# A change to a kernel

A Trainium2 kernel in raw Bass. Each change is traced through the code before it is run; then its result is given, and at the end why.

## The inputs

From the reference program:

~~~python
D_MODEL = 1024
BATCH = 1
SEQ = 1024
DEPTH = 1
ATT_HEADS = 8
ATT_HEAD_DIM = 64
ATT_WIDTH = ATT_HEADS * ATT_HEAD_DIM
Q_BLOCK = 128
FORGET_BIAS_CENTER = 2.0
GM_GROUPS = 4
GM_GROUP_DIM = 128
GM_WIDTH = GM_GROUPS * GM_GROUP_DIM
GM_CHUNK = 128
PEER_HEADS = 8
PEER_KEY_DIM = 256
PEER_HALF = PEER_KEY_DIM // 2
N_KEYS = 128
N_EXPERTS = N_KEYS * N_KEYS
PEER_TOPK = 16
PEER_TOK_BLOCK = 128
IN_COLS = 3 * ATT_WIDTH + ATT_HEADS + 2 * GM_WIDTH + 2 * D_MODEL
SPLIT_POINTS = (ATT_WIDTH, 2 * ATT_WIDTH, 3 * ATT_WIDTH, 3 * ATT_WIDTH + ATT_HEADS,
                3 * ATT_WIDTH + ATT_HEADS + 2 * GM_WIDTH,
                3 * ATT_WIDTH + ATT_HEADS + 2 * GM_WIDTH + D_MODEL)
EPS = 1e-6
kernel_name = "fox_gmlp_peer_adaln_hybrid"
_drawn_inputs = setup_inputs
def setup_inputs(seed: int = 0) -> dict:
    key = jax.random.key(seed)
    ks = jax.random.split(key, 20)
    nrm = jax.random.normal
    L, D = DEPTH, D_MODEL
    return {
        "x": nrm(ks[0], (BATCH, SEQ, D), jnp.float32),
        "c": nrm(ks[1], (BATCH, D), jnp.float32),
        "w_mod": nrm(ks[2], (L, D, 6 * D), jnp.float32) * (0.5 * D ** -0.5),
        "b_mod": nrm(ks[3], (L, 6 * D), jnp.float32) * 0.02,
        "norm1_g": 1.0 + 0.05 * nrm(ks[4], (L, D), jnp.float32),
        "w_in": nrm(ks[5], (L, D, IN_COLS), jnp.float32) * D ** -0.5,
        "b_forget": FORGET_BIAS_CENTER + 0.5 * nrm(ks[6], (L, ATT_HEADS), jnp.float32),
        "ln_v_g": 1.0 + 0.05 * nrm(ks[7], (L, GM_WIDTH), jnp.float32),
        "w_spatial": nrm(ks[8], (L, GM_GROUPS, GM_CHUNK, GM_CHUNK), jnp.float32) * GM_CHUNK ** -0.5,
        "b_spatial": 1.0 + 0.1 * nrm(ks[9], (L, GM_GROUPS, GM_CHUNK), jnp.float32),
        "w_branch_a": nrm(ks[10], (L, ATT_WIDTH, D), jnp.float32) * ATT_WIDTH ** -0.5,
        "w_branch_b": nrm(ks[11], (L, GM_WIDTH, D), jnp.float32) * GM_WIDTH ** -0.5,
        "w_out": nrm(ks[12], (L, D, D), jnp.float32) * D ** -0.5,
        "norm2_g": 1.0 + 0.05 * nrm(ks[13], (L, D), jnp.float32),
        "w_query": nrm(ks[14], (L, D, PEER_HEADS * PEER_KEY_DIM), jnp.float32) * D ** -0.5,
        "sub_keys": nrm(ks[15], (L, PEER_HEADS, 2, N_KEYS, PEER_HALF), jnp.float32) * PEER_HALF ** -0.5,
        "expert_u": nrm(ks[16], (L, N_EXPERTS, D), jnp.float32) * D ** -0.5,
        "expert_v": nrm(ks[17], (L, N_EXPERTS, D), jnp.float32) * PEER_HEADS ** -0.5,
        "final_g": 1.0 + 0.05 * nrm(ks[18], (D,), jnp.float32),
    }
def setup_inputs(seed=0):
    import zlib
    import numpy as np
    out = dict(_drawn_inputs(seed))
    spreads = {}
    factors = {'b_mod': 3.358,
     'norm1_g': 4.522,
     'b_forget': 2.716,
     'ln_v_g': 8.0,
     'b_spatial': 4.318,
     'norm2_g': 14.066}
    for name, (base, spread) in spreads.items():
        noise = np.random.default_rng([zlib.crc32(name.encode()), seed]).standard_normal(out[name].shape)
        drawn = base * np.exp(spread * noise) if base else spread * noise
        out[name] = __import__('jax').numpy.asarray(drawn.astype(out[name].dtype))
    for name, factor in factors.items():
        out[name] = (out[name] * factor).astype(out[name].dtype)
    return out
~~~

## The kernel

This version passes the check below. Parts that the changes do not touch are left out, as marked.

~~~python
from contextlib import ExitStack
import concourse.bass as bass
from concourse import mybir
F32 = mybir.dt.float32
F32R = mybir.dt.float32r
BF16 = mybir.dt.bfloat16
F16 = mybir.dt.float16
U32 = mybir.dt.uint32
ALU = mybir.AluOpType
ACT = mybir.ActivationFunctionType
AX = mybir.AxisListType
P = 128
D = 1024
SEQ = 1024
KD = D // P
TT = SEQ // P
HALF = 512
NH, DH = 8, 64
# ... lines 19 to 21 left out
PH, TOPK, NKEYS = 8, 16, 128
# ... lines 23 to 25 left out
CW = 256
# ... lines 27 to 30 left out
GATHERED = 3
DENSE = SEQ - GATHERED * P
HD = DENSE // 2
NEG = -1e30
LOWEST = -3.0e38
# ... lines 36 to 39 left out
class Core:
    def __init__(self, nc, ctx):
# ... lines 42 to 44 left out
        self.psum = ctx.enter_context(nc.psum_tensor("psum", [P, 8, HALF], F32))
# ... lines 46 to 66 left out
    def keep(self, name, shape, dt=F32):
# ... lines 68 to 74 left out
    def at(self, name, kb, shape, dt=F32):
        return self.nc.alloc_sbuf_tensor_at(name, shape, dt, offset=BASE + int(kb * KB))
    def dram(self, name, shape, dt=F32):
        return self.nc.dram_tensor(name, shape, dt, kind="Internal").ap()
# ... lines 79 to 90 left out
class WeightRing:
    def __init__(self, core, tag, raw, hi, lo, cw=CW, free=4, lasting=False):
# ... lines 93 to 100 left out
    def load(self, sp, s, i, parts, ahead=False):
# ... lines 102 to 107 left out
    def split_hi(self, nc, act, s, i, unit, parts=1):
        act.wait_ge(self.loaded[s], (i + 1) * 16 * parts)
        act.wait_ge(self.products, unit + 1)
        nc.scalar.activation(self.halves[s].hi[:], self.raw[s][:], ACT.Copy).then_inc(self.hi_done[s], 1)
# ... lines 112 to 145 left out
class Norm:
    def __init__(self, core, tag, xs, kb_xn, kb_squares, kb_tmp, kb_sums):
# ... lines 148 to 151 left out
        self.ss_done, self.ms_done, self.root_done, self.xn_done, self.turned, self.affine, self.halved, self.saved = (
            core.sem(f"{tag}_{n}") for n in ("ss_done", "ms_done", "root_done", "xn_done", "turned", "affine", "halved", "saved"))
# ... lines 154 to 163 left out
    def scale(self, nc, dve):
        dve.wait_ge(self.ss_done, 1)
        nc.vector.tensor_scalar(self.ss[:], self.ss[:], 1.0 / D, EPS, ALU.mult, ALU.add).then_inc(self.ms_done, 1)
# ... lines 167 to 169 left out
        for t in range(TT):
            nc.vector.tensor_scalar(self.xn[:, t, :], self.xs[:, t, :], self.rstd[:, t:t + 1], None, ALU.mult).then_inc(self.xn_done, 1)
class Middle:
    U = 8
    NC = D // CW
    def __init__(self, nc, core, t, x, w_a, w_b, w_out, y, yb_hi, yb_lo, m, h2, x2_dram):
        self.nc, self.core, self.t = nc, core, t
# ... lines 177 to 180 left out
        places = ((136, 152), (128, 144), (0, 8), (16, 24))
        self.out_halves = [Halves(core, f"ro_w{c}", *places[c], [P, KD, CW]) for c in range(self.NC)]
        self.gate = [core.at(f"mg_gate{b}", 184 + 8 * b, [P, 2, SEQ]) for b in range(2)]
        self.part = [core.at(f"mg_part{k}", 160 + 2 * k, [P, HALF]) for k in range(4)]
# ... lines 185 to 197 left out
        self.x2_done, self.squared, self.averaged, self.rooted, self.xn_done, self.turned, self.affine, self.halved = (
            core.sem(f"ro_{n}") for n in ("x2_done", "squared", "averaged", "rooted", "xn_done", "turned", "affine", "halved"))
# ... lines 200 to 230 left out
    def sync(self, sp):
# ... lines 232 to 239 left out
        sp.dma_start(self.g1[:], self.t.gate_rows[0:1, :].to_broadcast([P, D])).then_inc(self.g_in, 16)
# ... lines 241 to 253 left out
    def split_hi(self, act, c):
# ... lines 255 to 257 left out
        self.nc.scalar.activation(self.halves[c % 2].hi[:], self.raw[c % 2][:], ACT.Copy).then_inc(self.hi_done, 1)
# ... lines 259 to 264 left out
    def split_out_hi(self, act, c):
        act.wait_ge(self.out_loaded[c % 2], (c // 2 + 1) * 16)
        act.wait_ge(self.products, self.U * (3 if c == 0 else 4))
        self.nc.scalar.activation(self.out_halves[c].hi[:], self.raw[c % 2][:], ACT.Copy).then_inc(self.out_hi, 1)
# ... lines 269 to 274 left out
    def scalar(self, act):
# ... lines 276 to 280 left out
        def affine(tile):
            act.wait_ge(self.turned, tile + 1)
# ... lines 283 to 301 left out
    def vector(self, dve):
        nc = self.nc
        for n in range(self.U * self.NC):
# ... lines 305 to 309 left out
            nc.vector.tensor_tensor(self.part[k + side][:], self.core.bank[j % 4], self.gate[b][:, side, to],
                                    ALU.mult).then_inc(self.evicted, 1)
            if side:
                dve.drain()
                nc.vector.tensor_tensor(self.part[k][:], self.part[k][:], self.part[k + 1][:], ALU.add).then_inc(self.gate_used, 1)
# ... lines 315 to 319 left out
        def add_up(tile):
            ps = self.core.psum[:, 2 * (tile % 2):2 * (tile % 2) + 2, :].rearrange("p b n -> p (b n)")
            dve.wait_ge(self.out_products, self.tile_end[tile])
            nc.vector.tensor_tensor(self.scaled[:], ps, self.g1[:], ALU.mult).then_inc(self.tile_read, 1)
            dve.drain()
            dve.wait_ge(self.x_in[tile % 3], (tile // 3 + 1) * 16)
            nc.vector.tensor_tensor(self.xs[tile % 3][:], self.xs[tile % 3][:], self.scaled[:], ALU.add).then_inc(self.x2_done, 1)
        def normed(tile):
            at = slice(tile, tile + 1)
            dve.wait_ge(self.squared, tile + 1)
            nc.vector.tensor_scalar(self.ss[:, at], self.ss[:, at], 1.0 / D, EPS, ALU.mult, ALU.add).then_inc(self.averaged, 1)
# ... lines 331 to 333 left out
            if tile >= 2:
                dve.wait_ge(self.turned, tile - 1)
            nc.vector.tensor_scalar(self.xn[tile % 2][:], self.xs[tile % 3][:], self.rstd[:, at], None, ALU.mult).then_inc(self.xn_done, 1)
# ... lines 337 to 350 left out
    def tensor(self, pe):
        nc = self.nc
        for n in range(self.U * self.NC):
            c, j = n // self.U, n % self.U
            b, half, side = j // 4, j // 2 % 2, j % 2
            tokens, w = slice(half * HALF, (half + 1) * HALF), self.halves[c % 2]
# ... lines 357 to 372 left out
        def turn(tile):
# ... lines 374 to 379 left out
            last.then_inc(self.turned, 1)
# ... lines 381 to 402 left out
def front(nc, core, t, x, c_in, b_mod, norm1_g, norm2_g, ln_v_g, b_forget, norm, ring, ring_g, w_in, w_mod, w_spatial, b_spatial,
# ... lines 404 to 432 left out
    turned, var_done, root_done, wt_done, vn_done, mixed, read = (
        core.sem(f"gm_{n}") for n in ("turned", "var_done", "root_done", "wt_done", "vn_done", "mixed", "read"))
# ... lines 435 to 456 left out
    scored, logits, shifted, exped, prob_turned, copied_a, copied_v, weighed, normed = (
        core.sem(f"at_{n}") for n in ("scored", "logits", "shifted", "exped", "turned", "copied_a", "copied_v",
# ... lines 459 to 473 left out
    with nc.Block() as block:
        @block.sync
        def _(sp):
# ... lines 477 to 493 left out
            sp.wait_ge(norm.turned, len(norm_units))
# ... lines 495 to 512 left out
            def load_head(hd):
                s = hd % 2
                wait(sp, scored, (hd - 1) * TT)
                for part in range(2):
                    rows_at = slice(part * DH, (part + 1) * DH)
                    sp.dma_start(q[s][rows_at, :].bitcast(F32), t.qk_dram[part, hd * DH:(hd + 1) * DH, :]).then_inc(q_in[s], 16)
# ... lines 519 to 521 left out
                sp.dma_start(decay[s][:], t.decay_dram[hd:hd + 1, :].to_broadcast([P, SEQ])).then_inc(decay_in[s], 16)
# ... lines 523 to 558 left out
        def _(dve):
# ... lines 560 to 601 left out
            def variances():
# ... lines 603 to 609 left out
                nc.vector.tensor_scalar(mv[:, :, 1], mv[:, :, 1], EPS, None, ALU.add).then_inc(var_done, 1)
                dve.wait_ge(turned, 1)
                nc.vector.tensor_tensor(ws_t[:], core.bank[4].rearrange("p (g t) -> p g t", g=GG),
                                        t.tri[:].unsqueeze(1).to_broadcast([P, GG, P]), ALU.mult).then_inc(wt_done, 1)
            def normed_gv():
# ... lines 615 to 617 left out
                for c in range(TT):
                    nc.vector.tensor_scalar(gv[:, c, :], gv[:, c, :], mv[:, c, 0:1], rstd[:, c:c + 1],
                                            ALU.subtract, ALU.mult).then_inc(vn_done, 1)
                dve.wait_ge(ring.evicted, first[F + 1] + ring.FREE)
                nc.vector.scalar_tensor_tensor(out=e[0:NH, :], in0=z[0:NH, :], scalar=-1.0, in1=z[0:NH, :],
                                               op0=ALU.mult, op1=ALU.min).then_inc(nz_done, 1)
            def decays():
# ... lines 625 to 631 left out
                nc.vector.tensor_scalar(e[0:NH, :], e[0:NH, :], -8.0, None, ALU.mult).then_inc(cum_done, 1)
            def gating(n):
# ... lines 634 to 638 left out
                nc.vector.scalar_tensor_tensor(
                    out=x, in0=core.bank[4 + n % 3].rearrange("p (c t) -> p c t", c=4), scalar=t.lnv[:, g:g + 1],
                    in1=bs[:, g, :].unsqueeze(1).to_broadcast([P, 4, P]), op0=ALU.mult, op1=ALU.add).then_inc(read, 1)
# ... lines 642 to 685 left out
            def shift(u):
# ... lines 687 to 699 left out
                nc.vector.tensor_scalar(neg[:, u % 4:u % 4 + 1], mx[:, u % 4:u % 4 + 1], -DH ** -0.5, None,
                                        ALU.mult).then_inc(shifted, 1)
# ... lines 702 to 709 left out
            def divide(u):
# ... lines 711 to 714 left out
                nc.vector.tensor_scalar(v[:, qt, hd * DH:(hd + 1) * DH], core.bank[6][:, (u % 2) * DH:(u % 2 + 1) * DH],
                                        inv[:, u % 4:u % 4 + 1], None, ALU.mult).then_inc(normed, 1)
# ... lines 717 to 734 left out
        def _(pe):
# ... lines 736 to 761 left out
            def turn(n):
# ... lines 763 to 769 left out
                last.then_inc(norm.turned, 1)
# ... lines 771 to 787 left out
            for n, (kind, col, c, per) in enumerate(slots):
# ... lines 789 to 802 left out
                if n == 0:
# ... lines 804 to 807 left out
                    last.then_inc(turned, 1)
# ... lines 809 to 815 left out
            def gate_half(step):
                n, unit, part = step // 4, step // 2, step % 2
# ... lines 818 to 893 left out
        def _(act):
# ... lines 895 to 915 left out
            for n, (k, half) in enumerate(norm_units):
                act.wait_ge(norm.turned, n + 1)
# ... lines 918 to 922 left out
            for n, (kind, col, c, per) in enumerate(slots):
# ... lines 924 to 928 left out
                for j in range(per):
# ... lines 930 to 932 left out
                    if kind == "gv":
                        ins = nc.scalar.activation(gv[:, j, c * CW:(c + 1) * CW], bank[:, 0:CW], ACT.Gelu_apprx_tanh)
                    elif kind == "v":
                        ins = nc.scalar.activation(v[:, j, c * CW:(c + 1) * CW], bank[:, 0:CW], ACT.Copy)
                    elif kind == "u":
                        ins = nc.scalar.activation(u_t[:, 2 * c + j % 2, (j // 2) * HALF:(j // 2 + 1) * HALF],
                                                   bank[:], ACT.Gelu_apprx_tanh)
                    elif kind == "f":
                        ins = nc.scalar.activation(z[0:NH, j * HALF:(j + 1) * HALF], bank[0:NH, :], ACT.Identity,
                                                   bias=t.b_forget[0:NH, 0:1])
                    else:
# ... lines 944 to 947 left out
                        nc.scalar.activation(staged_r[use % 2][:], bank[:], ACT.Copy).then_inc(qk_hi, 1)
                    if kind != "qk":
                        ins.then_inc(ring.evicted, 1)
# ... lines 951 to 973 left out
            def copy(u):
# ... lines 975 to 978 left out
                nc.scalar.activation(prob_t[u % 2][:, 0:n, :].rearrange("p k q -> p (k q)"), core.bank[4][:, 0:n * P],
                                     ACT.Copy).then_inc(copied_a, 1)
            act.wait_ge(gates_turned, 1)
            nc.scalar.activation(rows8[:], core.bank[4][0:KD, 0:2 * P].rearrange("k (g p) -> k g p", g=2),
                                 ACT.Copy).then_inc(rows_ready, 1)
# ... lines 984 to 994 left out
            for n in range(8):
                to = slice((n % 2) * HALF, (n % 2 + 1) * HALF)
# ... lines 997 to 999 left out
                nc.scalar.activation(y.hi[:, n // 2, to], core.bank[n % 4], ACT.Copy).then_inc(y_hi, 1)
# ... lines 1001 to 1004 left out
        def _(pool):
# ... lines 1006 to 1008 left out
            nc.gpsimd.iota(t.iota16[:], pattern=[[1, TOPK]], base=0, channel_multiplier=0,
# ... lines 1010 to 1017 left out
            for use in range(2 * QK_USES):
                c, j = use // 4, use % 4
                rows_at = slice(c * CW + (j % 2) * P, c * CW + (j % 2 + 1) * P)
# ... lines 1021 to 1030 left out
class Ahead:
    TAIL = 4
    BLOCKS = NKEYS // 8
    def __init__(self, nc, core, t, expert_u, h):
        self.nc, self.core, self.t, self.h = nc, core, t, h
        self.u_rows = expert_u[0].rearrange("(i j) d -> j i d", j=NKEYS)
# ... lines 1037 to 1039 left out
        self.turned, self.hi_out, self.left, self.lo_out, self.hidden, self.gelued = (
            core.sem(f"ah_{n}", True) for n in ("turned", "hi_out", "left", "lo_out", "hidden", "gelued"))
# ... lines 1042 to 1044 left out
    def ut(self, hh, m, q):
        return hh[:, 4 * q:4 * q + 4, DENSE + m * P:DENSE + (m + 1) * P]
    def load(self, sp, n, m):
        sp.wait_ge(self.turned, n * 2 + 2)
# ... lines 1049 to 1052 left out
    def turn(self, pe, n, m, pair):
        pe.wait_ge(self.un_in[m], pair * 16 + 16)
        for q in range(2):
            pe.wait_ge(self.lo_out, n * 2 + (q + 1))
            for k in range(4):
                kb = 4 * q + k
                last = self.nc.tensor.matmul(self.turn_bank[q][:, k * P:(k + 1) * P], self.un[m][:, kb * P:(kb + 1) * P], self.t.ident[:],
                                             start=k == 0, stop=k == 3, is_transpose=True, skip_group_check=True)
            last.then_inc(self.turned, 1)
    def leave(self, pe, n, m):
        for q in range(2):
            pe.wait_ge(self.hi_out, n * 2 + (q + 1))
            self.nc.tensor.matmul(self.turn_bank[q].rearrange("p (k n) -> p k n", k=4), self.t.minus[:], self.ut(self.h.hi, m, q),
                                  start=False, stop=True, skip_group_check=True).then_inc(self.left, 1)
    def hide(self, pe, n, m, half):
        pe.wait_ge(self.lo_out, n * 2 + 4)
        pe.wait_ge(self.gelued, n * 2 + (half + 1))
        at, to = slice(DENSE + m * P, DENSE + (m + 1) * P), slice(half * HD, (half + 1) * HD)
        ops = [(a[:, k, at], b[:, k, to]) for a, b in ((self.h.lo, self.h.hi), (self.h.hi, self.h.lo), (self.h.hi, self.h.hi)) for k in range(KD)]
        for i, (lhsT, rhs) in enumerate(ops):
            last = self.nc.tensor.matmul(self.hide_bank[half][:, 0:HD], lhsT, rhs, start=i == 0, stop=i == len(ops) - 1)
        last.then_inc(self.hidden, 1)
    def upper(self, act, n, m):
        for q in range(2):
            act.wait_ge(self.turned, n * 2 + (q + 5))
            act.wait_ge(self.hidden, n * 2 + 2)
            self.nc.scalar.activation(self.ut(self.h.hi, m, q), self.turn_bank[q].rearrange("p (k n) -> p k n", k=4),
                                      ACT.Copy).then_inc(self.hi_out, 1)
    def lower(self, act, n, m):
        for q in range(2):
            act.wait_ge(self.left, n * 2 + (q + 1))
            self.nc.scalar.activation(self.ut(self.h.lo, m, q), self.turn_bank[q].rearrange("p (k n) -> p k n", k=4),
                                      ACT.Copy).then_inc(self.lo_out, 1)
# ... lines 1086 to 1090 left out
    def prime_tensor(self, pe):
        pe.sem_inc(self.turned, 4)
# ... lines 1093 to 1096 left out
def retrieve(nc, core, t, ring, sk, sk_in, w_query, h, pick_i, pick_j, gate, ahead, h_rows):
    sk_t = core.at("rt_sk_t", 80, [P, 2 * PH, NKEYS])
    q = [core.at(f"rt_q{s}", 128 + 8 * s, [P, 2, SEQ]) for s in range(2)]
    sc = [core.at(f"rt_sc{s}", 144 + 8 * s, [P, TT, 2, NKEYS]) for s in range(2)]
    rest = core.at("rt_rest", 160, [P, TT, 2, NKEYS])
    NSUM = TOPK + 7 * 8 + 8
# ... lines 1103 to 1118 left out
    with nc.Block() as block:
# ... lines 1120 to 1135 left out
        def _(pool):
            pool.sem_inc(ring.lo_done[1], 1)
            ring.split_lo(nc.gpsimd, pool, 1, 0, U)
            def decode(h, s):
                pool.wait_ge(placed, h + 1)
                for p in range(2):
                    nc.gpsimd.tensor_tensor(hot[p][:], ab[s][:, p, :].unsqueeze(2).to_broadcast([P, TT * TOPK, TOPK]),
                                            t.iota16[:].unsqueeze(1).to_broadcast([P, TT * TOPK, TOPK]),
                                            ALU.subtract).then_inc(apart, 1)
                for p in range(2):
                    hot4 = hot[p][:].rearrange("p (t k) a -> p t k a", t=TT)
                    pool.wait_ge(hot_done, h * 2 + (p + 1))
                    nc.gpsimd.tensor_tensor(hot4, hot4, top_f[s][:, :, p, :].unsqueeze(2).to_broadcast([P, TT, TOPK, TOPK]),
                                            ALU.mult).then_inc(picked, 1)
# ... lines 1150 to 1156 left out
        def _(pe):
# ... lines 1158 to 1178 left out
            for n in range(2 * GATHERED):
                tile, k0 = DENSE // P + n // 2, (n % 2) * 4
# ... lines 1181 to 1184 left out
                for k in range(4):
                    for a, hh in enumerate((h.lo, h.hi)):
# ... lines 1187 to 1199 left out
        def _(act):
# ... lines 1201 to 1204 left out
            nc.scalar.activation(t.minus[:], t.ident[:], ACT.Copy, scale=-1.0)
            for n in range(4):
                act.wait_ge(sk_turned, n + 1)
                nc.scalar.activation(sk_t[:, 4 * n:4 * n + 4, :].rearrange("d a k -> d (a k)"), core.bank[4 + n],
                                     ACT.Copy).then_inc(sc_copied, 1)
# ... lines 1210 to 1219 left out
            def chunk(i, s, first=False, last=False):
                if not last:
                    ring.split_hi(nc, act, 1 - s, i + s, i * 2 * U + (s + 1) * U)
                for half in range(2):
                    for j in range(2 * half, 2 * half + 2):
                        act.wait_ge(ring.products, ring.produced(i * 2 * U + (s * U + j)))
                        nc.scalar.activation(q[s][:, j % 2, half * HALF:(half + 1) * HALF], core.bank[j], ACT.Copy)
# ... lines 1227 to 1230 left out
                    for m in range(2 * half, 2 * half + 2):
                        act.wait_ge(scored, i * 8 + (s * 4 + m + 1))
                        nc.scalar.activation(sc[s][:, 2 * m:2 * m + 2, :, :].rearrange("p t q k -> p (t q k)"), core.bank[4 + m],
                                             ACT.Copy).then_inc(sc_copied, 1)
# ... lines 1235 to 1247 left out
            for n in range(2 * GATHERED):
                act.wait_ge(h_turned, n + 1)
                nc.scalar.activation(h_rows[:, n // 2, (n % 2) * HALF:(n % 2 + 1) * HALF], core.bank[4 + n % 4], ACT.Copy).then_inc(h_copied, 1)
# ... lines 1251 to 1264 left out
        def _(dve):
            def top16(values, rest, top, top_i, then=None):
# ... lines 1267 to 1269 left out
                for r in range(len(values)):
                    nc.vector.max_index(top_i[r][:, 0:8], top[r][:, 0:8], values[r])
                    ins = nc.vector.match_replace(rest[r], top[r][:, 0:8], values[r], LOWEST)
                if then is not None:
                    ins.then_inc(then, 1)
# ... lines 1275 to 1280 left out
            def search(h, s, parts=1):
                for part in range(parts):
                    dve.wait_ge(sc_copied, h * 4 + (4 + 4 // parts * (part + 1)))
                    if part == 0:
                        nc.vector.memset(einv[:], 0.0)
                    rows = [(tt, p) for tt in range(TT // parts * part, TT // parts * (part + 1)) for p in range(2)]
                    top16([sc[s][:, tt, p, :] for tt, p in rows], [rest[:, tt, p, :] for tt, p in rows],
                          [top[:, tt, p, :] for tt, p in rows], [top_i[:, tt, p, :] for tt, p in rows],
                          searched if part == parts - 1 else None)
                    dve.drain()
            def combine(s):
                nc.vector.tensor_copy(top_f[s][:], top_i[:])
                a, b = top[:, :, 0, :], top[:, :, 1, :]
                nc.vector.tensor_tensor(sums[:, :, 0:TOPK], b, a[:, :, 0:1].to_broadcast([P, TT, TOPK]), ALU.add)
                nc.vector.tensor_tensor(sums[:, :, TOPK:TOPK + 56].rearrange("p t (a b) -> p t a b", b=8),
                                        a[:, :, 1:8].unsqueeze(3).to_broadcast([P, TT, 7, 8]),
                                        b[:, :, 0:8].unsqueeze(2).to_broadcast([P, TT, 7, 8]), ALU.add)
                nc.vector.tensor_tensor(sums[:, :, TOPK + 56:NSUM], a[:, :, 8:16], b[:, :, 0:1].to_broadcast([P, TT, 8]), ALU.add)
                dve.drain()
                left = rest[:].rearrange("p t q k -> p (t q k)")[:, 0:TT * NSUM].rearrange("p (t n) -> p t n", t=TT)
                top16([sums[:, tt] for tt in range(TT)], [left[:, tt] for tt in range(TT)],
                      [best[:, tt, :] for tt in range(TT)], [place[:, tt, :] for tt in range(TT)])
                dve.drain()
            def locate(s):
# ... lines 1305 to 1310 left out
                nc.vector.tensor_tensor(best[:], best[:], esum[:].unsqueeze(2).to_broadcast([P, TT, TOPK]),
                                        ALU.subtract).then_inc(shifted, 1)
                nc.vector.tensor_scalar(less[:], place_f[:], float(TOPK), 8.0, ALU.is_lt, ALU.mult)
                dve.drain()
                nc.vector.tensor_scalar(eighth[:], eighth[:], -1.0, 0.0, ALU.add, ALU.max)
                nc.vector.tensor_tensor(less[:], less[:], place_f[:], ALU.add)
                dve.drain()
                nc.vector.scalar_tensor_tensor(out=a, in0=place_f[:], scalar=-64.0, in1=eighth[:], op0=ALU.add, op1=ALU.max)
                dve.drain()
                nc.vector.scalar_tensor_tensor(out=b, in0=a, scalar=-8.0, in1=less[:], op0=ALU.mult, op1=ALU.add)
                dve.drain()
                nc.vector.tensor_scalar(b, b, -8.0, 0.0, ALU.add, ALU.max)
                dve.drain().then_inc(placed, 1)
            def conclude(h, s, alone=False):
                at = bass.ds(h * TOPK, TOPK)
                for p, pick in enumerate((pick_i, pick_j)):
                    if alone:
                        nc.vector.tensor_tensor(hot[p][:], ab[s][:, p, :].unsqueeze(2).to_broadcast([P, TT * TOPK, TOPK]),
                                                t.iota16[:].unsqueeze(1).to_broadcast([P, TT * TOPK, TOPK]), ALU.is_equal)
                        dve.drain()
                    hot4 = hot[p][:].rearrange("p (t k) a -> p t k a", t=TT)
                    if alone:
                        nc.vector.tensor_tensor(hot4, hot4, top_f[s][:, :, p, :].unsqueeze(2).to_broadcast([P, TT, TOPK, TOPK]), ALU.mult)
                        dve.drain()
                    else:
                        dve.wait_ge(picked, h * 2 + (p + 1))
                    nc.vector.tensor_reduce(pick[:, :, at], hot4, AX.X, ALU.add)
                dve.wait_ge(exped, h + 1)
                nc.vector.tensor_reduce(esum[:], e[:], AX.X, ALU.add)
                dve.drain()
                nc.vector.reciprocal(einv[:], esum[:])
                dve.drain()
                nc.vector.tensor_tensor(gate[:, :, at], e[:], einv[:].unsqueeze(2).to_broadcast([P, TT, TOPK]), ALU.mult)
                dve.drain()
            def head(h, s):
                search(h, s)
                dve.wait_ge(exped, h)
                combine(s)
                conclude(h - 1, 1 - s)
                locate(s)
            LAST = PH - 1
            dve.sem_inc(ring.lo_done[0], 1)
            ring.split_lo(nc.vector, dve, 0, 0, 0)
            search(0, 0, parts=2)
            combine(0)
            locate(0)
            with dve.Fori(0, NPAIR - 1) as i:
                for s in range(2):
                    head(i * 2 + (s + 1), 1 - s)
# ... lines 1360 to 1384 stand in the diff
        with nc.Block() as block:
            @block.gpsimd
            def _(pool):
                nc.gpsimd.iota(self.iota[:], pattern=[[1, NKEYS], [0, 2]], base=0, channel_multiplier=0,
                               allow_small_or_imprecise_dtypes=True).then_inc(iota_done, 1)
                pool.wait_ge(iota_done, 1)
                core.clear_second(pool)
            @block.tensor
            def _(pe):
                for a, src in enumerate((pick_i, pick_j, gate)):
                    for half in range(2):
                        for k in range(4):
                            last = nc.tensor.transpose(core.bank[2 * a + half][:, k * P:(k + 1) * P], src[:, half * 4 + k, :], t.ident[:])
# ... lines 1398 to 1406 stand in the diff
                    tile = TT - GATHERED + g
# ... lines 1408 to 1415 stand in the diff
                                               op0=ALU.mult, op1=ALU.subtract)
    def job(self, k):
        n = self.ahead.TAIL + k
        return n, n % 2
# ... lines 1420 to 1437 stand in the diff
        ahead.turn(pe, n, m, n // 2)
        ahead.leave(pe, n, m)
        for g in range(self.GROUPS):
            pe.wait_ge(self.hot_dve, g + 1)
            for q in range(self.G // 4):
                if g >= 1:
                    pe.wait_ge(self.evicted, 4 * (g - 1) + q + 1)
                for tt in range(4):
                    pair, one = (q * 4 + tt) // 2, tt % 2
                    for k in range(2):
                        last = nc.tensor.matmul(self.core.bank[4 + q][:, tt * P:(tt + 1) * P],
                                                self.hot_g[1 - k][g % 2][:, pair, :, one], self.hot_i[g % 2][:, pair, :, one],
                                                start=k == 0, stop=k == 1)
                last.then_inc(self.copied, 1)
            pe.drain().then_inc(self.placed, 1)
            k = g // 3
            if k < self.JOBS and g % 3 < 2:
                ahead.hide(pe, *self.job(k), g % 3)
            if k + 1 < self.JOBS and g % 3 >= 1:
                n, m = self.job(k + 1)
                if g % 3 == 1:
                    ahead.turn(pe, n, m, n // 2)
                else:
                    ahead.leave(pe, n, m)
    def scalar(self, act):
        ahead = self.ahead
        ahead.upper(act, *self.job(0))
        ahead.lower(act, *self.job(0))
        for g in range(self.GROUPS):
            tile = g // self.NG
            s = tile % 2
            if g % self.NG == 0 and tile >= 2:
                act.wait_ge(self.stored[s], tile // 2 * 16)
            for q in range(self.G // 4):
                act.wait_ge(self.copied, 4 * g + q + 1)
                b0 = (g % self.NG) * self.G + q * 4
                self.nc.scalar.activation(self.w[s][:, :, b0:b0 + 4], self.core.bank[4 + q].rearrange("p (t j) -> p j t", t=4), ACT.Copy,
                                          scale=1.0 / self.GATE_SCALE).then_inc(self.evicted, 1)
            k = g // 3
            if k < self.JOBS and g % 3 < 2:
                ahead.gelu(act, self.job(k)[0], g % 3)
            if k + 1 < self.JOBS and g % 3 >= 1:
                (ahead.upper if g % 3 == 1 else ahead.lower)(act, *self.job(k + 1))
# ... lines 1481 to 1499 left out
def experts(nc, core, t, expert_u, expert_v, h, h_rows, acc, g_row, g_gate, ahead, scatter):
    PRIME = 24
    NSTEP = NKEYS // 2
    NB = DENSE // t.WB
    NKEPT = 4
    NU = 2 * (DENSE // P) - NKEPT
# ... lines 1506 to 1515 left out
    ch = [Halves(core, f"ex_c{s}", 64 + 10 * s, 69 + 10 * s, [P, 2, DENSE]) for s in range(2)]
# ... lines 1517 to 1520 left out
    dot, act_dot, coef = (core.at(f"ex_{n}", 199.6875 + k / 16, [P, ROWS]) for k, n in enumerate(("dot", "act_dot", "coef")))
    u_rows = expert_u[0].rearrange("(i j) d -> j i d", j=NKEYS)
    v_rows = expert_v[0].rearrange("(i j) d -> j i d", j=NKEYS)
# ... lines 1524 to 1526 left out
    turned, u_hi, u_lo, v_hi, v_lo, hidden, gelued, weighed, c_hi, c_lo, summed, added = (
        core.sem(f"ex_{n}") for n in ("turned", "u_hi", "u_lo", "v_hi", "v_lo", "hidden", "gelued", "weighed", "c_hi", "c_lo",
# ... lines 1529 to 1538 left out
    def ut(hh, e, k, n=1):
        at = slice(DENSE + e * P, DENSE + (e + 1) * P)
        return hh[:, k, at] if n == 1 else hh[:, k:k + n, at]
    def load_u(sp, i, j, first=False):
        c, n = i * PERIOD + j, units(j) // 2
        if not first:
            sp.wait_ge(turned, before(i, j, PRIME))
# ... lines 1546 to 1558 left out
    HIDE_BANKS, TURN_BANKS, SHARE_BANKS, at = [], [], [], 0
# ... lines 1560 to 1572 left out
    LAST_SHARE_BANKS, at = {}, 0
# ... lines 1574 to 1577 left out
    with nc.Block() as block:
# ... lines 1579 to 1631 left out
        def _(pe):
            pe.sem_inc(turned, PRIME)
# ... lines 1634 to 1636 left out
            def turn(i, j, q, bank):
                if q == 0:
                    pe.wait_ge(un_in, i * (PERIOD * 16) + (j * 16 + 16))
                for k in range(4):
                    kb = (q % 2) * 4 + k
                    last = nc.tensor.transpose(core.bank[bank][:, k * P:(k + 1) * P], un[:, q // 2, kb * P:(kb + 1) * P], t.ident[:])
                last.then_inc(turned, 1)
            def hide(n, bank):
# ... lines 1645 to 1647 left out
                for m, (lhsT, rhs) in enumerate(ops):
                    last = nc.tensor.matmul(core.bank[bank][:, 0:HD], lhsT, rhs, start=m == 0, stop=m == len(ops) - 1)
                last.then_inc(hidden, 1)
            def share(s, n, out, kept):
                tt, dh = n // 2, n % 2
                ops = [(a[:, e, tt * P:(tt + 1) * P], b[:, e, dh * HALF:(dh + 1) * HALF]) for a, b in passes(ch[s], vh) for e in range(2)]
                for m, (lhsT, rhs) in enumerate(ops):
# ... lines 1655 to 1668 left out
            def step(i, j, held, hiding=True, turning=True):
                s = j % 2
                def take(kind, step_of, n):
                    bank, unit = held.pop(0)
# ... lines 1673 to 1709 left out
        def _(act):
# ... lines 1711 to 1715 left out
            def split_u(i, j, banks, quads=None):
                for q in quads or range(units(j)):
                    act.wait_ge(turned, before(i, j, q + 1 + PRIME))
                    nc.scalar.activation(ut(h.hi, q // 2, (q % 2) * 4, 4), core.bank[banks[q]].rearrange("p (k n) -> p k n", k=4),
                                         ACT.Copy).then_inc(u_hi, 1)
            def split_v(c):
                act.wait_ge(vn_in, c * 16 + 16)
                act.wait_ge(summed, c * NU + PRIME)
                nc.scalar.activation(vh.hi[:], vn[:], ACT.Copy).then_inc(v_hi, 1)
            def gelu(i, j, banks):
                c, s = i * PERIOD + j, j % 2
                for n in range(4):
# ... lines 1728 to 1736 left out
                    nc.scalar.activation(ch[s].hi[:, e, half * HD:(half + 1) * HD], x, ACT.Copy).then_inc(c_hi, 1)
            def gelu_dots(c, part):
                act.wait_ge(dotted, c * 2 + (part + 1))
                to = slice(3 * part, 3 * part + 3)
                nc.scalar.activation(act_dot[:, to], dot[:, to], ACT.Gelu_apprx_tanh).then_inc(dot_gelued, 1)
            def indices(c, s, n=2 * ROWS):
                nc.scalar.activation(row[s][:, 0:n], g_rows[:, bass.ds(c * ROWS, n)], ACT.Copy).then_inc(indexed, 1)
# ... lines 1744 to 1776 left out
        def _(dve):
# ... lines 1778 to 1784 left out
            nc.vector.memset(core.psum[:, 4:8, :].rearrange("p b n -> p (b n)"), 0.0).then_inc(cleared, 1)
# ... lines 1786 to 1792 left out
            def row_dot(c, k):
                dve.wait_ge(u_row_in[k % 3], rows_in(c, k))
                nc.vector.tensor_tensor_reduce(out=u_row[k % 3][:], in0=u_row[k % 3][:], in1=h_rows[:, k % 3, :], scale=1.0,
                                               scalar=0.0, op0=ALU.mult, op1=ALU.add, accum_out=dot[:, k:k + 1]).then_inc(row_used, 1)
                if k % 3 == 2:
                    dve.drain().then_inc(dotted, 1)
            def row_add(c, k):
                if k % 3 == 0:
                    dve.wait_ge(dot_gelued, c * 2 + (k // 3 + 1))
                    nc.vector.tensor_tensor(coef[:, k:k + 3], act_dot[:, k:k + 3], gates[:, bass.ds(c * ROWS + k, 3)], ALU.mult)
                    dve.drain()
                to = acc[:, DENSE // P + k % 3, :]
                dve.wait_ge(v_row_in[k % 3], rows_in(c, k))
                nc.vector.scalar_tensor_tensor(out=to, in0=v_row[k % 3][:], scalar=coef[:, k:k + 1], in1=to,
                                               op0=ALU.mult, op1=ALU.add).then_inc(row_used, 1)
            def weigh(i, j, use, dots=None, adds=None):
                c, s = i * PERIOD + j, j % 2
                dve.wait_ge(w_in[s], use * 16 + 16)
                for n in range(4):
# ... lines 1812 to 1819 left out
                    nc.vector.tensor_tensor(x, x, w[s][:, half * NB // 2:(half + 1) * NB // 2, e * t.WB:(e + 1) * t.WB],
                                            ALU.mult).then_inc(weighed, 1)
# ... lines 1822 to 1832 left out
            def add(i, j, turning=True):
                c = i * PERIOD + j
                for n in range(NU):
                    to = acc[:, (NKEPT + n) // 2, (n % 2) * HALF:(n % 2 + 1) * HALF]
                    dve.wait_ge(summed, c * NU + (n + 1 + PRIME))
                    nc.vector.tensor_tensor(to, core.bank[SHARE_BANKS[j][n] if turning else LAST_SHARE_BANKS[j][n]], to, ALU.add).then_inc(added, 1)
# ... lines 1839 to 1882 left out
def finish(nc, core, t, final_g, acc, out):
# ... lines 1884 to 1890 left out
    with nc.Block() as block:
        @block.sync
        def _(sp):
            sp.dma_start(g2[:], t.gate_rows[1:2, :].to_broadcast([P, D])).then_inc(g_in[0], 16)
# ... lines 1895 to 1897 left out
            sp.dma_start(fg[:], final_g.rearrange("(a d) -> a d", a=1).to_broadcast([P, D])).then_inc(g_in[1], 16)
# ... lines 1899 to 1903 left out
        def _(pool):
            pool.wait_ge(g_in[0], 16)
            for c in range(3, TT, 2):
                nc.gpsimd.tensor_tensor(acc[:, c, :], acc[:, c, :], g2[:], ALU.mult).then_inc(scaled, 1)
        @block.vector
        def _(dve):
            dve.wait_ge(g_in[0], 16)
            def total(c):
# ... lines 1912 to 1920 left out
                nc.vector.tensor_tensor(xs[:, c, :], xs[:, c, :], acc[:, c, :], ALU.add).then_inc(summed, 1)
            def average(c):
                dve.wait_ge(squared, c + 1)
                nc.vector.tensor_scalar(ss[:, c:c + 1], ss[:, c:c + 1], 1.0 / D, EPS, ALU.mult, ALU.add).then_inc(averaged, 1)
            def norm(c):
# ... lines 1926 to 1930 left out
                nc.vector.scalar_tensor_tensor(out=xs[:, c, :], in0=xs[:, c, :], scalar=inv[:, c:c + 1], in1=fg[:],
                                               op0=ALU.mult, op1=ALU.mult).then_inc(normed, 1)
# ... lines 1933 to 1954 left out
        core = Core(nc, ctx)
# ... lines 1956 to 2025 left out
~~~

## The check

Each version is built for the chip and then run in the instruction-level simulator with its race detector on. The run must end, and the outputs must be finite and agree with the reference within bounds. A version can fail by a data race, a semaphore race, a deadlock, NaN or inf, wrong values, a read of memory that it has not written, or a refusal by the build. The simulator fills memory that was never written with NaN and refuses most reads of bytes that still belong to an earlier tile.

## Change 1, to the kernel above

~~~diff
--- before.py
+++ after.py
@@ -1360,25 +1360,27 @@
             head(LAST, 1)
             conclude(LAST, 1, alone=True)
 class Scatter:
-    G = 16
+    G, LOW = 16, 8
     def __init__(self, nc, core, t, ahead):
         self.nc, self.core, self.t, self.ahead = nc, core, t, ahead
         G, B = self.G, t.WB
         self.NG, self.GROUPS, self.TILES = B // G, DENSE // G, DENSE // B
         self.JOBS = ahead.BLOCKS - ahead.TAIL
         assert 3 * self.JOBS <= self.GROUPS
-        self.it, self.jt = core.at("sc_it", 172, [P, SEQ], F16), core.at("sc_jt", 174, [P, SEQ], F16)
-        self.gp = [core.at(f"sc_g{k}", 176 + 2 * k, [P, SEQ], F16) for k in range(2)]
+        self.it = core.at("sc_it", 172, [P, DENSE], F16)
+        self.gp = [core.at(f"sc_g{k}", 173.25 + 1.25 * k, [P, DENSE], F16) for k in range(2)]
         self.iota = core.at("sc_iota", 196, [P, NKEYS, 2], F16)
-        places = [*range(140, 172, 4)]
-        self.hot_j = [core.at(f"sc_hj{s}", places.pop(), [P, G // 2, NKEYS, 2], F16) for s in range(2)]
+        places = [*range(140, 164, 4)]
+        self.high = core.at("sc_high", 164, [P, P // 2, NKEYS // self.LOW, 2], F16)
+        self.low = [core.at(f"sc_low{k}", 168 + 2 * k, [P, P // 2, self.LOW, 2], F16) for k in range(2)]
+        self.j_high, self.j_low = (core.at(f"sc_j{n}", kb, [P, DENSE], F16) for n, kb in (("high", 175.75), ("low", 177)))
         self.hot_i, hot_g0, hot_g1 = ([core.at(f"sc_{n}{s}", places.pop(), [P, G // 2, NKEYS, 2], F16) for s in range(2)]
                                       for n in ("hi", "hg", "hl"))
         self.hot_g = [hot_g0, hot_g1]
         self.w = [core.at(f"sc_w{s}", 64 * s, [P, NKEYS, B]) for s in range(2)]
         self.copied, self.hot_dve, self.placed, self.evicted = (core.sem(f"sc_{n}") for n in ("copied", "hot_dve", "placed", "evicted"))
         self.stored = core.sems("sc_stored", 2)
-    GATE_SCALE = 2.0 ** 15
+    GATE_SCALE, ROUND = 2.0 ** 15, 1.5 * 2.0 ** 23
     def prepare(self, pick_i, pick_j, gate, g_row, g_gate):
         nc, core, t = self.nc, self.core, self.t
         turned, iota_done = core.sem("sc_turned"), core.sem("sc_iota_done")
@@ -1398,9 +1400,8 @@
                     last.then_inc(turned, 1)
             @block.scalar
             def _(act):
-                for a, dst in enumerate((self.it, self.jt)):
-                    act.wait_ge(turned, a + 1)
-                    nc.scalar.activation(dst[:], core.psum[:, 2 * a:2 * a + 2, :].rearrange("p b n -> p (b n)"), ACT.Copy)
+                act.wait_ge(turned, 1)
+                nc.scalar.activation(self.it[:], core.psum[:, 0:2, :].rearrange("p b n -> p (b n)")[:, 0:DENSE], ACT.Copy)
             @block.vector
             def _(dve):
                 for g in range(GATHERED):
@@ -1408,8 +1409,17 @@
                     nc.vector.scalar_tensor_tensor(out=g_row[:, :, g], in0=pick_i[:, tile, :], scalar=float(NKEYS),
                                                    in1=pick_j[:, tile, :], op0=ALU.mult, op1=ALU.add)
                     nc.vector.tensor_copy(g_gate[:, :, g], gate[:, tile, :])
+                dve.wait_ge(turned, 2)
+                part = core.at("sc_part", 140, [P, DENSE])
+                keys_j = core.psum[:, 2:4, :].rearrange("p b n -> p (b n)")[:, 0:DENSE]
+                nc.vector.tensor_scalar(part[:], keys_j, 1.0 / self.LOW, -0.5 + 0.5 / self.LOW, ALU.mult, ALU.add)
+                dve.drain()
+                nc.vector.tensor_scalar(self.j_high[:], part[:], self.ROUND, -self.ROUND, ALU.add, ALU.add)
+                dve.drain()
+                nc.vector.scalar_tensor_tensor(out=self.j_low[:], in0=self.j_high[:], scalar=-float(self.LOW), in1=keys_j,
+                                               op0=ALU.mult, op1=ALU.add)
                 dve.wait_ge(turned, 3)
-                left = core.psum[:, 4:6, :].rearrange("p b n -> p (b n)")
+                left = core.psum[:, 4:6, :].rearrange("p b n -> p (b n)")[:, 0:DENSE]
                 nc.vector.tensor_scalar(self.gp[0][:], left, self.GATE_SCALE, None, ALU.mult)
                 dve.drain()
                 nc.vector.scalar_tensor_tensor(out=self.gp[1][:], in0=left, scalar=self.GATE_SCALE, in1=self.gp[0][:],
@@ -1420,18 +1430,36 @@
     def pairs(self, v, g):
         return v[:, g * self.G:(g + 1) * self.G].rearrange("p (a b) -> p a b", b=2).unsqueeze(2).to_broadcast(
             [P, self.G // 2, NKEYS, 2])
+    def parts(self, dve, tile):
+        nc = self.nc
+        tokens = slice(tile * P, (tile + 1) * P)
+        def over(v, n):
+            return v[:, tokens].rearrange("p (a b) -> p a b", b=2).unsqueeze(2).to_broadcast([P, P // 2, n, 2])
+        dve.drain()
+        for dst, v in ((self.high, self.j_high), (self.low[1], self.j_low)):
+            n = dst.shape[2]
+            nc.vector.tensor_tensor(dst[:], self.iota[:, 0:n, :].unsqueeze(1).to_broadcast([P, P // 2, n, 2]), over(v, n), ALU.is_equal)
+        dve.drain()
+        nc.vector.tensor_tensor(self.low[0][:], self.low[1][:], over(self.gp[0], self.LOW), ALU.mult)
+        dve.drain()
+        nc.vector.tensor_tensor(self.low[1][:], self.low[1][:], over(self.gp[1], self.LOW), ALU.mult)
+        dve.drain()
     def vector(self, dve):
-        nc = self.nc
+        nc, H, L = self.nc, NKEYS // self.LOW, self.LOW
         keys = self.iota[:].unsqueeze(1).to_broadcast([P, self.G // 2, NKEYS, 2])
         for g in range(self.GROUPS):
-            s = g % 2
+            s, m = g % 2, g % (P // self.G)
+            if m == 0:
+                self.parts(dve, g * self.G // P)
             if g >= 2:
                 dve.wait_ge(self.placed, g - 1)
-            nc.vector.tensor_tensor(self.hot_j[s][:], keys, self.pairs(self.jt, g), ALU.is_equal)
             nc.vector.tensor_tensor(self.hot_i[s][:], keys, self.pairs(self.it, g), ALU.is_equal)
-            dve.drain()
-            nc.vector.tensor_tensor(self.hot_g[0][s][:], self.hot_j[s][:], self.pairs(self.gp[0], g), ALU.mult)
-            nc.vector.tensor_tensor(self.hot_g[1][s][:], self.hot_j[s][:], self.pairs(self.gp[1], g), ALU.mult).then_inc(self.hot_dve, 1)
+            pairs = slice(m * self.G // 2, (m + 1) * self.G // 2)
+            high = self.high[:, pairs].unsqueeze(3).to_broadcast([P, self.G // 2, H, L, 2])
+            for k in range(2):
+                low = self.low[k][:, pairs].unsqueeze(2).to_broadcast([P, self.G // 2, H, L, 2])
+                ins = nc.vector.tensor_tensor(self.hot_g[k][s][:].rearrange("p a (h l) b -> p a h l b", l=L), high, low, ALU.mult)
+            ins.then_inc(self.hot_dve, 1)
     def tensor(self, pe):
         nc, ahead = self.nc, self.ahead
         n, m = self.job(0)
~~~

### Trace

1. The hunks in order.
 - Constructor: `LOW = 8`; `sc_it`, `sc_g0` and `sc_g1` shrink to DENSE columns; `sc_jt` and `sc_hj*` go. `sc_high`, `sc_low0/1`, `sc_jhigh` and `sc_jlow` come in, and `places` shortens.
 - `ROUND` is added.
 - `prepare`, scalar: only `it` is copied, after `turned` 1.
 - `prepare`, vector: waits `turned` 2, forms `sc_part`, `j_high` and `j_low` from PSUM banks 2 and 3, then the gate parts.
 - `parts`: one-hot rows for a 128-token tile.
 - `vector`: calls `parts`, drops the `hot_j` compare and one drain, and builds `hot_g` from high times low through five-dimensional views.

2. Numbers. DENSE = 1024 - 3*128 = 640, GROUPS = 640/16 = 40, JOBS = 16 - 4 = 12, and 36 <= 40. `sc_w0` at 0 and `sc_w1` at 64, [P, 128, B] F32, are unchanged. `t.WB` is not printed, but the added code does not use it: `parts` uses P = 128.

3. Do the new buffers overlap? `it` takes 1280 bytes: 172 to 173.25. `gp` takes 173.25 to 174.5 and 174.5 to 175.75. `j_high` takes 175.75 to 177 and `j_low` 177 to 178.25. The old four ended at 180. `places` is 140..160 by 4, six entries for six pops of 4 KiB: hi0 160, hi1 156, hg0 152, hg1 148, hl0 144, hl1 140. `high` is 64*16*2*2 = 4096 bytes, 164 to 168. Each `low` is 64*8*2*2 = 2048 bytes, 168 to 170 and 170 to 172. All lie inside the range 140 to 180 that the old version owned, and none overlap among themselves.

4. `sc_part` at 140, 2560 bytes, is the exception: it lies over `sc_hl1`, and it is written in `prepare`, earlier than anything at 140 was before. Could pick or gate data stand there? `rt_q1` is at 136, [P, 2, 1024] F32, 8 KiB, so 140 to 144 is the query buffer's all through `retrieve`, while `pick_i`, `pick_j` and `gate` are filled by every head. They therefore cannot be there. `sc_hl1` is first written by DVE in group 1, after the block has ended and after drains on the same engine. Closed.

5. Scalar in `prepare`: `act.wait_ge(turned, 1)` covers both transposes of `pick_i` (banks 0 and 1), since the increment is on the last of eight and the Trainium skill's TensorE page states that matmuls complete in program order. The removed second wait guarded only `jt`. Its replacement is `dve.wait_ge(turned, 2)`, before the first read of banks 2 and 3. By then PE writes banks 4 and 5, and ACT reads 0 and 1, so no bank is shared between engines. `dve.wait_ge(turned, 3)` still stands before `left`.

6. Is the rounding right? part = j/8 - 0.5 + 0.0625 = j/8 - 0.4375. For j = 0: -0.4375, which rounds to 0. For j = 7: 0.4375, to 0. For j = 8: 0.5625, to 1. For j = 127: 15.4375, to 15. Adding 12582912, where the fp32 spacing is 1, leaves no half-way case; the vector page gives fp32 compute. j_low = j - 8*j_high: 0, 7, 0, 7. These are exact in F16. Picks are sums of a single integer and zeros, hence exact.

7. Ordering in that chain: `part`, drain, `j_high`, drain, `j_low`, with `gp[0]`, drain, `gp[1]` after. `j_low` has `in0` in SBUF and `in1` in PSUM, so only one tensor input is from PSUM, which is legal. `keys_j` is 640 contiguous columns over two banks. `j_low` is not read before the next block, and `parts` begins with `dve.drain()`.

8. `parts`, tile 0: `over(self.j_high, 16)` is v[:, 0:128] as [P, 64, 1, 2] broadcast to [P, 64, 16, 2]; the iota side is [P, 1, 16, 2] broadcast likewise. Both have three free dimensions, as the existing `keys` operand has. Tile 4 (g = 32) takes tokens 512 to 640, the end of the tensors. `low[1]` receives the one-hot, then drain, then `low[0] = low[1] * gp0`, drain, then `low[1]` in place times `gp1`, drain. The in-place write is at identical addresses, and `low[0]` has already read its source.

9. Does a later `parts` overwrite data still in use? At g = 8 it overwrites `high` and `low` before the `placed` wait. Their only readers are the DVE multiplies of groups 0 to 7, and the opening drain finishes those. PE reads only `hot_i` and `hot_g`.

10. `vector`, g = 0: m = 0, `parts`, no wait, `hot_i[0]`, `hot_g[0][0]`, `hot_g[1][0]` with `hot_dve` 1. g = 2: waits `placed` 1, which PE raises on a drain after group 0. g = 39: m = 7, pairs 56 to 64, waits `placed` 38. PE waits `hot_dve` g + 1. The removed drain stood between `hot_j` and its reader; now the reader's source is `parts`, which ends with a drain. `hot_i` and `hot_g[0]` carry no increment of their own. The engine page gives DVE a strict FIFO, and the old code already had `hot_g[0]` covered by the increment on `hot_g[1]`; `hot_i` is two instructions ahead on the same queue. No cycle arises, since DVE needs PE only two groups back.

11. Values: element (a, h, l, b) is high[a, h, b] * low[a, l, b], at column h*8 + l = j. One factor is 0 or 1, so F16 gives the same gate parts as before. The rank partition stays fixed, and `hot_i` is unchanged.

12. Are the five-dimensional operands legal? The Trainium skill's page on DVE operands calls the tensor-tensor layout three 3-D patterns. Free steps of `high`: a 32 x8, h 2 x16, l 0 x8, b 1 x2. Since 32 = 16*2, a and h fold into step 2 x128, leaving three. `low`: a 16 x8, h 0 x16, l 2 x8, b 1 x2; l and b fold into step 1 x16, leaving three. The output is contiguous, 2048 elements, and folds to one. Every operand fits three dimensions if the builder folds mergeable dimensions. The printed lines show no other four-free-dimension operand, so this remains open, though nothing shows a refusal.

13. Forecast. Addresses, waits, drains and arithmetic all close. The riskiest new access is the high-times-low multiply: its data are closed by the last `dve.drain()` in `parts`, and its shape by the folding in step 12, with a build refusal as the remaining risk. A pass is the likelier outcome.

Verdict before the run: it passes the check (chance of passing: 77 in 100).

### Result

The version passed the check. It also gave the right result on a Trainium2 chip.

## Why change 1 passed

A near version failed with a data race:

~~~text
RaceCondition: Single-core race (core 0)
WRITE(sc_part_10733) without proper synchronization with prior op WRITE(g_row_10645) which is DVE instruction #2000, but this WRITE is only synchronized with DVE instructions through #1999.
Prior Instruction I-10726 : DVE TensorScalarPtr out=[dt.float32@g_row_10645_set:[[384, 128], [3, 128]]] in=[dt.float32@pick0_8577_set+640:[[1024, 128], [1, 128]], 128, dt.float32@pick1_8578_set+640:[[1024, 128], [1, 128]]] op0=AluOpType.mult reverse0=False op1=AluOpType.add reverse1=False apply_transpose=False is_tensor_scalar_addr=False is_scalar_tensor_tensor=True is_tensor_tensor_scan=False negate_second_output=False 
[cut]
~~~

From that version to this one (the hunks that bear on the fault; 4 others are left out):

~~~diff
--- before.py
+++ after.py
@@ -1412,5 +1411,5 @@
                     nc.vector.tensor_copy(g_gate[:, :, g], gate[:, tile, :])
                 dve.wait_ge(turned, 2)
-                part = core.at("sc_part", 200.5, [P, DENSE])
+                part = core.at("sc_part", 140, [P, DENSE])
                 keys_j = core.psum[:, 2:4, :].rearrange("p b n -> p (b n)")[:, 0:DENSE]
                 nc.vector.tensor_scalar(part[:], keys_j, 1.0 / self.LOW, -0.5 + 0.5 / self.LOW, ALU.mult, ALU.add)
~~~

The easiest place to break is the new scratch `sc_part`, 2560 bytes per partition. DVE writes it soon after its undrained writes of `g_row` and `g_gate`; `dve.wait_ge(turned, 2)` orders it after PE only.

`part = core.at("sc_part", 140, [P, DENSE])` keeps it right. It lies at 140 to 142.5, inside `sc_hl1` (140 to 144), which holds no scatter data until the group loop. `rt_q1` held that place during `retrieve`, an earlier block.

The near version had `core.at("sc_part", 200.5, [P, DENSE])`, 200.5 to 203. Its message names WRITE(`sc_part_10733`) against WRITE(`g_row_10645`), DVE instruction #2000, with synchronization only through #1999. So the two share bytes and nothing orders the second write after the first. The instruction printed is the `scalar_tensor_tensor` into `g_row`. The line that places `g_row` is left out; the overlap comes from the message.

The passing version still has no drain between these writes, so distinct bytes protect them. The deciding rule comes from the message: program order on DVE does not by itself synchronize two writes of the same bytes. The drains after `part`, `j_high` and `gp[0]` order the later chain.

The trace in hindsight. The forecast was right. Step 4 decided it, placing `sc_part` over `sc_hl1` and asking which data could stand there. It asked only for pick and gate data; it did not ask about `g_row` and `g_gate`, written just before on DVE without a drain, and `g_row` is what the near version hit; its message does not name `g_gate`.



Recounted: 640 columns, 40 groups, six places from 140 to 160, the rounding cases 0, 7, 8 and 127, and `placed` 38 at g = 39.

The result settles step 12's open doubt: the builder accepted the five-dimensional operands. Step 10's loss of the drain after `hot_i` also stood in simulator and chip. Step 2 leaves `t.WB` open because its line is left out; its other counts hold.

To carry over. When a change adds scratch at a fixed SBUF address, check its byte range against every buffer that the same DVE queue wrote just before without a drain, as well as against buffers of earlier blocks.
